# A change to a kernel

A Trainium2 kernel in raw Bass. Each change is traced through the code before it is run; then its result is given, and at the end why.

## The inputs

From the reference program:

~~~python
D_MODEL = 1024
BATCH = 1
SEQ = 256
DEPTH = 1
D_MIX = D_MODEL
D_POOL = D_MIX // 2
POOL_WINDOWS = (2, 4, 8, 16)
N_POOL_GROUPS = len(POOL_WINDOWS)
POOL_GROUP = D_POOL // N_POOL_GROUPS
D_ATTN = D_MIX - D_POOL
HEAD_DIM = 64
N_HEADS = D_ATTN // HEAD_DIM
DILATED_PATTERNS = ((128, 1), (512, 4), (2048, 16))
Q_BLOCK = 128
N_EXPERTS = 32
TOP_K = 4
D_EXPERT = D_MODEL
SWIGLU_LIMIT = 7.0
SWIGLU_ALPHA = 1.702
EPS = 1e-5
NEG_INF = -1e30
kernel_name = 'hybrid_pool_dilated_attn_moe'
_drawn_inputs = setup_inputs
def setup_inputs(seed: int = 0) -> dict:
    key = jax.random.key(seed)
    ks = jax.random.split(key, 14)
    f32 = jnp.float32
    d_in = D_POOL + 3 * D_ATTN
    nrm = lambda k, shape, scale: jax.random.normal(k, shape, f32) * scale
    return {
        'x': nrm(ks[0], (BATCH, SEQ, D_MODEL), 1.0),
        'g_mix': 1.0 + nrm(ks[1], (DEPTH, D_MODEL), 0.02),
        'w_in': nrm(ks[2], (DEPTH, D_MODEL, d_in), D_MODEL ** -0.5),
        'w_pool': nrm(ks[3], (DEPTH, N_POOL_GROUPS, POOL_GROUP, POOL_GROUP), POOL_GROUP ** -0.5),
        'pool_scale': 1.0 + nrm(ks[4], (DEPTH, D_POOL), 0.02),
        'w_out': nrm(ks[5], (DEPTH, D_MIX, D_MODEL), D_MIX ** -0.5),
        'g_ffn': 1.0 + nrm(ks[6], (DEPTH, D_MODEL), 0.02),
        'w_router': nrm(ks[7], (DEPTH, D_MODEL, N_EXPERTS), D_MODEL ** -0.5),
        'b_router': nrm(ks[8], (DEPTH, N_EXPERTS), 0.01),
        'w_gu': nrm(ks[9], (DEPTH, N_EXPERTS, D_MODEL, 2 * D_EXPERT), D_MODEL ** -0.5),
        'b_gu': nrm(ks[10], (DEPTH, N_EXPERTS, 2 * D_EXPERT), 0.01),
        'w_down': nrm(ks[11], (DEPTH, N_EXPERTS, D_EXPERT, D_MODEL), D_EXPERT ** -0.5),
        'b_down': nrm(ks[12], (DEPTH, N_EXPERTS, D_MODEL), 0.01),
        'g_final': 1.0 + nrm(ks[13], (D_MODEL,), 0.02),
    }
def setup_inputs(seed=0):
    import zlib
    import numpy as np
    out = dict(_drawn_inputs(seed))
    spreads = {}
    factors = {'b_gu': 8.0, 'b_down': 8.0, 'g_final': 2.745}
    for name, (base, spread) in spreads.items():
        noise = np.random.default_rng([zlib.crc32(name.encode()), seed]).standard_normal(out[name].shape)
        drawn = base * np.exp(spread * noise) if base else spread * noise
        out[name] = __import__('jax').numpy.asarray(drawn.astype(out[name].dtype))
    for name, factor in factors.items():
        out[name] = (out[name] * factor).astype(out[name].dtype)
    return out
~~~

## The kernel

This version passes the check below. Parts that the changes do not touch are left out, as marked.

~~~python
from contextlib import ExitStack
import concourse.bass as bass
import numpy as np
from concourse import mybir
F32 = mybir.dt.float32
F32R = mybir.dt.float32r
I32 = mybir.dt.int32
U32 = mybir.dt.uint32
ALU = mybir.AluOpType
ACT = mybir.ActivationFunctionType
AX = mybir.AxisListType
P = 128
T, D = 256, 1024
TT = T // P
DC = D // P
DP = 512
DA = 512
H, HD = 8, 64
WINDOWS = (2, 4, 8, 16)
PATTERNS = ((128, 1), (512, 4), (2048, 16))
E, K, FE = 32, 4, 1024
LIMIT, ALPHA, EPS = 7.0, 1.702, 1e-5
NEG = -1e30
SLOTS = 64
PAD = 16
N_IN = DP + 3 * DA
UW = 2048
RAW = 6
GU_U, DN_U = 4, 2
EARLY = RAW - GU_U
ITER_U = 2 * (GU_U + DN_U)
PRE_U = GU_U
# ... lines 33 to 39 stand in the diff
def constants():
    c = np.zeros((P, N_CONST), np.float32)
    def put(name, a):
        lo, hi = _AT[name]
        c[:a.shape[0], lo:hi] = a
    r = np.arange(P)
    put("ident", np.eye(P))
    put("earlier", r[:, None] < r[None, :])
    put("ones", np.ones((P, P)))
    put("stack", np.concatenate([np.eye(SLOTS)] * 2))
# ... lines 50 to 56 stand in the diff
    put("count1", seen[P:])
    put("invcount", np.tile(np.concatenate([1.0 / np.minimum(np.arange(PAD) + 1.0, w) for w in WINDOWS]), (P, 1)))
    return c
def hybrid_layer(nc, x, g_mix, w_in, w_pool, pool_scale, w_out, g_ffn, w_router, b_router,
                 w_gu, b_gu, w_down, b_down, g_final, consts, out):
    KB = 1024
    with ExitStack() as ctx:
        def sem(name):
            return ctx.enter_context(nc.semaphore(name))
# ... lines 66 to 68 left out
        def at(name, shape, dt, off):
            size = 4
            for s in shape[1:]:
                size *= s
            assert off + size <= arena_bytes, (name, off, size)
            return nc.alloc_sbuf_tensor_at(name, shape, dt, offset=base + off)
        raw = at("raw", [P, RAW, 2, UW], F32, 0)
        h2 = at("h2", [P, TT, D], F32, 96 * KB)
        gu = at("gu", [P, FE], F32, 128 * KB)
        gate = at("gate", [P, DC, SLOTS], F32, 132 * KB)
        sig = at("sig", [P, DC, SLOTS], F32, 134 * KB)
        lin = at("lin", [P, DC, SLOTS], F32, 136 * KB)
        actT = at("actT", [P, 2, DC, SLOTS], F32, 138 * KB)
# ... lines 82 to 89 stand in the diff
        gfin = at("gfin", [P, D], F32, 120 * KB)
        wout = at("wout", [P, DC, D], F32, 64 * KB)
        wsp = [at(f"wsp{n}", [P, 2, UW], F32R, off * KB) for n, off in enumerate((112, 158))]
        xr = at("xr", [P, TT, D], F32, 96 * KB)
        hTh = at("hTh", [P, DC, T], F32R, 104 * KB)
# ... lines 95 to 105 left out
        W = PAD + T
# ... lines 107 to 110 left out
        wrt = at("wrt", [P, DC, E], F32, 141 * KB)
# ... lines 112 to 119 left out
        onehot = at("onehot", [P, TT, K, E], F32, 128 * KB)
        weighted = at("weighted", [P, TT, K, E], F32, 129 * KB)
        top = [0]
        def small(name, shape, dt=F32):
            size = 4
            for s in shape[1:]:
                size *= s
            top[0] += (size + 31) // 32 * 32
            return at(name, shape, dt, top[0] - (size + 31) // 32 * 32)
        top[0] = 198 * KB + 4 * TT * H * (HD + 1)
        cst = small("cst", [P, N_CONST])
        brt = small("brt", [P, E])
        vecT = small("vecT", [P, 2 * DC + 4])
        ssq = small("ssq", [P, TT])
        inv = small("inv", [P, TT])
        rs = small("rs", [P, TT])
        mxs = small("mxs", [P, 2, H])
        nmx = small("nmx", [P, 2, H])
        rden = small("rden", [P, 2, H])
        scrap = small("scrap", [P, 1])
        top[0] = 198 * KB
        lg = small("lg", [P, TT, E])
        v8 = small("v8", [P, TT, 8])
        i8 = small("i8", [P, TT, 8], U32)
        i4 = small("i4", [P, TT, K])
        nv1 = small("nv1", [P, TT])
        e4 = small("e4", [P, TT, K])
        s4 = small("s4", [P, TT])
        r4 = small("r4", [P, TT])
        g4 = small("g4", [P, TT, K])
        mask = small("mask", [P, TT, E])
        comb = small("comb", [P, TT, E])
        rank1 = small("rank1", [P, TT, E])
        rank = small("rank", [P, TT, E])
        most = small("most", [P, 1])
        over = small("over", [P, 4])
# ... lines 156 to 163 stand in the diff
        GU = (0, 2)
        Y = (4, 5)
        M = (6, 7)
        def c_(name, rows=P):
            lo, hi = _AT[name]
            return cst[0:rows, lo:hi]
        def bc(ap, *dims):
            return ap.broadcast_to(list(dims))
        x_loaded = [sem(f"x_loaded{t}") for t in range(TT)]
        raw_loaded = [sem(f"raw_loaded{s}") for s in range(RAW)]
        win_loaded = [sem(f"win_loaded{c}") for c in range(DC)]
        const_loaded, vec_loaded, wout_loaded = sem("const_loaded"), sem("vec_loaded"), sem("wout_loaded")
        wpool_loaded, router_loaded = sem("wpool_loaded"), sem("router_loaded")
        bgu_loaded, bdown_loaded = sem("bgu_loaded"), sem("bdown_loaded")
        gffn_loaded, gfin_loaded = sem("gffn_loaded"), sem("gfin_loaded")
        out_weighted, out_ready = sem("out_weighted"), [sem(f"out_ready{t}") for t in range(TT)]
        stored = sem("stored")
        squares, inv_ready, rstd_ready, scaled = sem("squares"), sem("inv_ready"), sem("rstd_ready"), sem("scaled")
        dve_step, pool_step = sem("dve_step"), sem("pool_step")
        vec_turned, vec_ready = sem("vec_turned"), sem("vec_ready")
        x_turned, hTh_ready, hTl_ready = sem("x_turned"), sem("hTh_ready"), sem("hTl_ready")
        win_high, win_low, ymix_dve = sem("win_high"), sem("win_low"), sem("ymix_dve")
        u_summed, qk_summed = sem("u_summed"), sem("qk_summed")
        win_used, q_ready, k_ready, u_ready, v_ready = (
            sem("win_used"), sem("q_ready"), sem("k_ready"), sem("u_ready"), sem("v_ready"))
        windows_summed, means_ready = sem("windows_summed"), sem("means_ready")
        pads_ready, pooled_ready, ypool_done, ypool_ready = (
            sem("pads_ready"), sem("pooled_ready"), sem("ypool_done"), sem("ypool_ready"))
        scores, masked, max_ready, exp_done, probs = (
            sem("scores"), sem("masked"), sem("max_ready"), sem("exp_done"), sem("probs"))
        probs_turned, prT_act, prT_dve, attended, yat_ready, yat_turned, ymix_ready = (
            sem("probs_turned"), sem("prT_act"), sem("prT_dve"), sem("attended"), sem("yat_ready"),
            sem("yat_turned"), sem("ymix_ready"))
        half_added = sem("half_added")
        projected, h2_turned, h2T_act, h2T_dve, logits = (
            sem("projected"), sem("h2_turned"), sem("h2T_act"), sem("h2T_dve"), sem("logits"))
        top_ready, exp4_done, mask_ready, ranked, comb_ready, comb_turned = (
            sem("top_ready"), sem("exp4_done"), sem("mask_ready"), sem("ranked"), sem("comb_ready"),
            sem("comb_turned"))
# ... lines 203 to 215 stand in the diff
        def landed(n):
            return (n // RAW + 1) * 16
        block = ctx.enter_context(nc.Block())
        @block.sync
        def _(sp):
            for t in range(TT):
                sp.dma_start(acc[:, t, :], x[0, t * P:(t + 1) * P, :]).then_inc(x_loaded[t], 16)
            sp.dma_start(cst[:], consts).then_inc(const_loaded, 16)
# ... lines 224 to 233 stand in the diff
            sp.dma_start(gffn[:], g_ffn.broadcast_to([P, D])).then_inc(gffn_loaded, 16)
            sp.wait_ge(ysc_zeroed, 1)
            for h in range(2):
                sp.dma_start(ysc[h * SLOTS:h * SLOTS + E, 0, :], b_down[0, :, h * 512:(h + 1) * 512]).then_inc(bdown_loaded, 16)
            def load(e, first, slot_unit):
                s = slot_unit % RAW
                dst = raw[:, s].rearrange("p r n -> p (r n)")
                if first < GU_U:
                    src = w_gu[0, bass.ds(e, 1), 2 * first * P:2 * (first + 1) * P, :].rearrange(
                        "a (p r) n -> p (a r n)", r=2)
                else:
                    u = first - GU_U
                    src = w_down[0, bass.ds(e, 1), 4 * u * P:4 * (u + 1) * P, :].rearrange(
                        "a (p r) n -> p (a r n)", r=4)
                sp.dma_start(dst, src).then_inc(raw_loaded[s], 16)
            for c in range(PRE_U):
                sp.wait_ge(win_low, 2 * c + 2)
                load(0, c, c)
            sp.wait_ge(projected, 3)
            for k in range(EARLY):
                load(1, k, PRE_U + k)
            sp.wait_ge(rounds_ready, 1)
            last_pair = sp.snap(sp.value_load(further[0:1, 0:1], min_val=0, max_val=T // SLOTS - 1) * PAIRS + (PAIRS - 1))
            sp.dma_start(gfin[:], g_final.rearrange("(a n) -> a n", a=1).broadcast_to([P, D])).then_inc(gfin_loaded, 16)
            def iteration(i, last):
                a = pair_of(i) * 2
                nxt = pair_of(i + 1) * 2
                for k in range(EARLY, ITER_U + (0 if last else EARLY)):
# ... lines 262 to 264 left out
                    sp.wait_ge(unit_used, i * ITER_U + PRE_U + at_ - RAW + 1)
# ... lines 266 to 275 left out
            with sp.Fori(0, last_pair) as i:
                iteration(i, False)
            iteration(last_pair, True)
            for t in (1, 0):
                sp.wait_ge(out_ready[t], 1)
                sp.dma_start(out[0, t * P:(t + 1) * P, :], outs[:, t, :]).then_inc(stored, 16)
            sp.wait_ge(stored, 16 * TT)
        @block.gpsimd
        def _(pool):
# ... lines 285 to 289 left out
            pool.memset(uT[:, :, 0:PAD], 0.0).then_inc(pads_ready, 1)
            pool.memset(vau[:, :, :, HD:HD + 1], 1.0).then_inc(pads_ready, 1)
            pool.memset(ysc[:, 0, :], 0.0).then_inc(ysc_zeroed, 1)
# ... lines 293 to 295 left out
            link(pool.tensor_tensor(wsA[:, :, 1:W], uT[:, :, 1:W], uT[:, :, 0:W - 1], ALU.add))
            link(pool.tensor_tensor(wsB[:, 1:4, 3:W], wsA[:, 1:4, 3:W], wsA[:, 1:4, 1:W - 2], ALU.add))
            link(pool.tensor_tensor(wsA[:, 2:4, 7:W], wsB[:, 2:4, 7:W], wsB[:, 2:4, 3:W - 4], ALU.add))
            pool.tensor_tensor(wsB[:, 3:4, 15:W], wsA[:, 3:4, 15:W], wsA[:, 3:4, 7:W - 8], ALU.add).then_inc(windows_summed, 1)
            pool.wait_ge(windows_summed, 1)
            pool.wait_ge(win_used, DC)
            for g, w in enumerate(WINDOWS):
                ins = pool.tensor_tensor(mixT[:, 4 + g, 0:PAD], (wsA, wsB)[g % 2][:, g, PAD:2 * PAD],
                                         c_("invcount")[:, g * PAD:(g + 1) * PAD], ALU.mult)
            link(ins)
            pool.wait_ge(means_ready, 1)
            pool.tensor_tensor(mixT[:, 4:8, :], mixT[:, 4:8, :], uT[:, :, PAD:W], ALU.subtract).then_inc(pooled_ready, 1)
            pool.wait_ge(projected, 3)
            pool.memset(comb2[:], 0.0).then_inc(comb2_zeroed, 1)
# ... lines 310 to 330 stand in the diff
        @block.scalar
        def _(act):
            act.dma_start(vecs[0:DC, :], g_mix.rearrange("a (c p) -> (a c) p", p=P)).then_inc(vec_loaded, 16)
            act.dma_start(vecs[DC:DC + 4, :], pool_scale.rearrange("a (c p) -> (a c) p", p=P)).then_inc(vec_loaded, 16)
            act.dma_start(vecs[DC + 4:2 * DC + 4, :], g_ffn.rearrange("a (c p) -> (a c) p", p=P)).then_inc(vec_loaded, 16)
            act.wait_ge(const_loaded, 16)
            act.activation(scrap[:], c_("ones")[:, 0:1], ACT.Sqrt)
# ... lines 338 to 343 left out
            def win_part(c):
# ... lines 345 to 347 left out
                act.activation(wsp[c % 2][:, 0, :], raw[:, c // 2, c % 2, :], ACT.Copy).then_inc(win_high, 1)
            win_part(0)
            act.wait_ge(vec_ready, 1)
            for b in range(4):
                act.wait_ge(x_turned, b + 1)
                for c in (2 * b, 2 * b + 1):
                    ins = act.activation(hTh[:, c, :], ps[:, b, (c % 2) * T:(c % 2 + 1) * T], ACT.Copy,
                                         scale=vecT[:, c:c + 1])
# ... lines 356 to 359 left out
            act.activation(uT[:, :, PAD:W], ps[:, 4:6, :].rearrange("p a (b t) -> p (a b) t", b=2),
                           ACT.Copy).then_inc(u_ready, 1)
            act.wait_ge(qk_summed, 1)
            act.activation(qT[:].rearrange("p c t -> p (c t)"), ps[:, 0:2, :].rearrange("p a b -> p (a b)"),
                           ACT.Copy).then_inc(q_ready, 1)
            def exps(tile, pr, sm):
                act.wait_ge(max_ready, tile + 1)
                for s in range(H):
                    ins = act.activation(pr[:, s, :], sm[:, s, :], ACT.Exp, bias=nmx[:, tile, s:s + 1])
# ... lines 369 to 371 left out
            for g, w in enumerate(WINDOWS):
                ins = act.activation(mixT[:, 4 + g, PAD:T], (wsA, wsB)[g % 2][:, g, 2 * PAD:W], ACT.Copy, scale=1.0 / w)
# ... lines 374 to 376 left out
            for g in range(4):
                ins = act.activation(mixT[:, g, :], ps[:, 6 + g // 2, (g % 2) * T:(g % 2 + 1) * T], ACT.Copy,
                                     scale=vecT[:, DC + g:DC + g + 1])
            ins.then_inc(ypool_ready, 1)
            exps(1, pr0, sm0)
            for n in (0, 2, 4):
                act.wait_ge(probs_turned, n + 1)
                act.activation(prT[:, 4 * n:4 * n + 4, :].rearrange("p a b -> p (a b)"), ps[:, 4 + n % 4, :],
                               ACT.Copy).then_inc(prT_act, 1)
            act.wait_ge(yat_turned, 1)
            act.activation(mixT[:, 4:6, :].rearrange("p a b -> p (a b)"), ps[:, 6, :], ACT.Copy).then_inc(ymix_ready, 1)
            def sum_squares(t):
                act.wait_ge(added, 1 + t)
                act.activation(junk2[t][:], acc[:, t, :], ACT.Square, accum_out=ssq[:, t:t + 1]).then_inc(squares, 1)
            def turned_scaled(t):
                act.wait_ge(h2_turned, 2 * t + 1)
                for c in range(4):
                    ins = act.activation(h2T[:, c, t * P:(t + 1) * P], ps[:, 4 + 2 * t, c * P:(c + 1) * P], ACT.Copy,
                                         scale=vecT[:, DC + 4 + c:DC + 5 + c])
# ... lines 396 to 405 left out
            act.activation(scrap[:], c_("ones")[:, 0:1], ACT.Exp)
            act.wait_ge(top_ready, 1)
            for t in range(TT):
                act.activation(e4[:, t, :], v8[:, t, 0:K], ACT.Exp, bias=nv1[:, t:t + 1],
                               accum_out=s4[:, t:t + 1]).then_inc(exp4_done, 1)
            def gather_copy(job, count):
                act.wait_ge(gathered, count)
                act.activation(xT[:, 4 * job:4 * job + 4].rearrange("p c e s -> p (c e s)"),
                               ps[:, M[job], :], ACT.Copy).then_inc(xT_ready, 1)
            def gu_copy(e, half, used):
                act.wait_ge(unit_used, used)
                if not isinstance(e, int):
                    act.wait_ge(gu_turned, e)
                act.activation(gu[:], ps[:, GU[half]:GU[half] + 2, :].rearrange("p a b -> p (a b)"),
                               ACT.Copy).then_inc(gu_copied, 1)
            def sigmoid(e):
                act.wait_ge(gate_clipped, e + 1)
# ... lines 423 to 432 stand in the diff
            act.wait_ge(rounds_ready, 1)
            last_pair = act.snap(act.value_load(further[0:1, 0:1], min_val=0, max_val=T // SLOTS - 1) * PAIRS + (PAIRS - 1))
            sigmoid(0)
            def used(i, k):
                return i * ITER_U + (PRE_U + k)
            def iteration(i, last):
# ... lines 439 to 443 left out
                y_copy(i, 0, used(i, 6))
                if not last:
                    gu_copy(i * 2 + 2, 0, used(i, 10))
                    sigmoid(i * 2 + 2)
                    y_copy(i, 1, used(i, 12))
# ... lines 449 to 456 stand in the diff
            for t in range(TT):
                act.wait_ge(added, last_pair * 4 + 6 + TT + 2 * t)
                act.activation(junk3[t][:], acc[:, t, :], ACT.Square, accum_out=ssq[:, t:t + 1]).then_inc(squares, 1)
            for t in range(TT):
# ... lines 461 to 464 left out
            act.activation(outs[:, 0, :], outs[:, 0, :], ACT.Copy, scale=rs[:, 0:1]).then_inc(out_ready[0], 1)
        @block.vector
        def _(dve):
# ... lines 468 to 473 left out
            dve.tensor_scalar(neg0[:], c_("count0"), 0.0, NEG, ALU.is_equal, ALU.mult)
            link(dve.tensor_scalar(neg1[:], c_("count1"), 0.0, NEG, ALU.is_equal, ALU.mult))
            dve.wait_ge(squares, 2)
            link(dve.tensor_scalar(inv[:], ssq[:], 1.0 / D, EPS, ALU.mult, ALU.add))
            dve.reciprocal(inv[:], inv[:]).then_inc(inv_ready, 1)
            dve.wait_ge(rstd_ready, 1)
            for t in range(TT):
                dve.tensor_scalar(xr[:, t, :], acc[:, t, :], rs[:, t:t + 1], None, ALU.mult).then_inc(scaled, 1)
# ... lines 482 to 484 left out
            def win_rest(c):
                dve.wait_ge(win_high, c + 1)
                dve.tensor_tensor(wsp[c % 2][:, 1, :], raw[:, c // 2, c % 2, :], wsp[c % 2][:, 0, :].bitcast(F32),
                                  ALU.subtract).then_inc(win_low, 1)
            win_rest(0)
            for b in range(4):
                dve.wait_ge(hTh_ready, b + 1)
                for c in (2 * b, 2 * b + 1):
                    ins = dve.scalar_tensor_tensor(
                        out=hTl[:, c, :], in0=ps[:, b, (c % 2) * T:(c % 2 + 1) * T], scalar=vecT[:, c:c + 1],
                        in1=hTh[:, c, :].bitcast(F32), op0=ALU.mult, op1=ALU.subtract)
# ... lines 496 to 505 left out
            def mask_and_max(n, sm, bank, neg, keys):
                dve.wait_ge(scores, n + 1)
                dve.scalar_tensor_tensor(
                    out=sm[:], in0=ps[:, bank:bank + H * keys // 512, :].rearrange("p a (b k) -> p (a b) k", k=keys),
                    scalar=HD ** -0.5, in1=bc(neg[:].rearrange("p (a k) -> p a k", a=1), P, H, keys),
                    op0=ALU.mult, op1=ALU.add).then_inc(masked, 1)
                dve.wait_ge(masked, n + 1)
                link(dve.tensor_reduce(mxs[:, n, :], sm[:], AX.X, ALU.max))
                dve.tensor_scalar(nmx[:, n, :], mxs[:, n, :], -1.0, None, ALU.mult).then_inc(max_ready, 1)
            def times_count(n, pr, count, keys):
                dve.wait_ge(exp_done, n + 1)
                dve.tensor_tensor(pr[:], pr[:], bc(c_(count).rearrange("p (a k) -> p a k", a=1), P, H, keys),
                                  ALU.mult).then_inc(probs, 1)
# ... lines 519 to 538 left out
            def add_mixer(t, lo, hi, count):
                dve.wait_ge(projected, count)
# ... lines 541 to 549 left out
            def inverse_tile(t, count):
                dve.wait_ge(squares, count + 1)
                link(dve.tensor_scalar(inv[:, t:t + 1], ssq[:, t:t + 1], 1.0 / D, EPS, ALU.mult, ALU.add))
                dve.reciprocal(inv[:, t:t + 1], inv[:, t:t + 1]).then_inc(inv_ready, 1)
            def normalise(t):
                dve.wait_ge(rstd_ready, t + 2)
                dve.scalar_tensor_tensor(out=h2[:, t, :], in0=acc[:, t, :], scalar=rs[:, t:t + 1], in1=gffn[:],
                                         op0=ALU.mult, op1=ALU.mult).then_inc(scaled, 1)
            def top(t):
                dve.wait_ge(logits, t + 1)
                link(dve.scalar_tensor_tensor(out=lg[:, t, :], in0=ps[:, t, 0:E], scalar=rs[:, t:t + 1],
                                              in1=brt[:], op0=ALU.mult, op1=ALU.add))
                link(dve.max(v8[:, t, :], lg[:, t, :]))
                link(dve.max_index(i8[:, t, :], v8[:, t, :], lg[:, t, :]))
            add_mixer(0, 0, 2, 1).then_inc(added, 1)
# ... lines 565 to 570 left out
            add_mixer(1, 1, 2, 3).then_inc(added, 1)
# ... lines 572 to 576 left out
            dve.tensor_scalar(nv1[:], v8[:, :, 0], -1.0, None, ALU.mult).then_inc(top_ready, 1)
            link(dve.tensor_copy(i4[:], i8[:, :, 0:K]))
            link(dve.tensor_tensor(onehot[:].rearrange("p t k e -> p (t k) e"),
                                   bc(c_("experts").rearrange("p (a e) -> p a e", a=1), P, TT * K, E),
                                   bc(i4[:].rearrange("p t (k a) -> p (t k) a", a=1), P, TT * K, E), ALU.is_equal))
            dve.tensor_reduce(mask[:], onehot[:].rearrange("p t k e -> p t e k"), AX.X, ALU.add).then_inc(mask_ready, 1)
            dve.wait_ge(exp4_done, 2)
            link(dve.reciprocal(r4[:], s4[:]))
            link(dve.tensor_tensor(g4[:], e4[:], bc(r4[:].rearrange("p (t a) -> p t a", a=1), P, TT, K), ALU.mult))
            link(dve.tensor_tensor(weighted[:].rearrange("p t k e -> p (t k) e"),
                                   onehot[:].rearrange("p t k e -> p (t k) e"),
                                   bc(g4[:].rearrange("p t (k a) -> p (t k) a", a=1), P, TT * K, E), ALU.mult))
            link(dve.tensor_reduce(comb[:], weighted[:].rearrange("p t k e -> p t e k"), AX.X, ALU.add))
            dve.wait_ge(comb2_zeroed, 1)
            for h in range(2):
                ins = dve.tensor_copy(comb2[:, :, h * SLOTS:h * SLOTS + E], comb[:])
            ins.then_inc(comb_ready, 1)
            dve.wait_ge(ranked, 1)
            dve.wait_ge(mask_ready, 1)
# ... lines 596 to 616 stand in the diff
            link(dve.tensor_reduce(nover[:], over[:], AX.X, ALU.add))
            dve.tensor_copy(further[:], nover[:]).then_inc(rounds_ready, 1)
            dve.wait_ge(rounds_ready, 1)
            last_pair = dve.snap(dve.value_load(further[0:1, 0:1], min_val=0, max_val=T // SLOTS - 1) * PAIRS + (PAIRS - 1))
# ... lines 621 to 631 stand in the diff
                dve.wait_ge(gsig_done, e + 1)
                dve.scalar_tensor_tensor(out=actT[:, half], in0=lin[:], scalar=1.0, in1=sig[:], op0=ALU.add,
                                         op1=ALU.mult).then_inc(act_ready, 1)
            def add_scattered(i, job):
# ... lines 636 to 666 stand in the diff
                dve.tensor_tensor(part, ps[:, job, :], part, ALU.add).then_inc(added, 1)
            dve.wait_ge(gfin_loaded, 16)
            inverse_tile(0, 2 * TT)
            dve.wait_ge(added, last_pair * 4 + 8 + TT)
            link(dve.tensor_tensor(outs[:, 1, :], acc[:, 1, :], gfin[:], ALU.mult))
            inverse_tile(1, 2 * TT + 1)
            dve.wait_ge(rstd_ready, 5)
            dve.tensor_scalar(outs[:, 1, :], outs[:, 1, :], rs[:, 1:2], None, ALU.mult).then_inc(out_ready[1], 1)
        @block.tensor
        def _(pe):
            def mm(out_, lhsT, rhs, start=True, stop=True, shared=False):
                return pe.matmul(out_, lhsT, rhs, start=start, stop=stop, skip_group_check=shared)
            def stay_awake(n, bank=3):
                for _ in range(n):
                    mm(ps[:, bank, :], c_("ident"), cst[:, 0:512])
            pe.wait_ge(const_loaded, 16)
            stay_awake(2)
            pe.wait_ge(vec_loaded, 48)
            pe.transpose(ps[:, 7, 0:2 * DC + 4], vecs[:], c_("ident", 2 * DC + 4)[:, 0:2 * DC + 4]).then_inc(vec_turned, 1)
            def turn(src, done):
                for c in range(DC):
                    for t in range(TT):
                        ins = pe.transpose(ps[:, c // 2, (c % 2) * T + t * P:(c % 2) * T + (t + 1) * P],
                                           src[:, t, c * P:(c + 1) * P], c_("ident"))
# ... lines 691 to 694 left out
            def by_channel(c, bank, column):
                wh, wl = wsp[c % 2][:, 0, :], wsp[c % 2][:, 1, :]
                first, last = c == 0, c == DC - 1
                for j in range(4):
                    o = ps[:, bank + j // 2, (j % 2) * T:(j % 2 + 1) * T]
                    cols = slice(column + j * P, column + (j + 1) * P)
                    mm(o, wh[:, cols], hTh[:, c, :], start=first and j % 2 == 0, stop=False, shared=True)
                    mm(o, wh[:, cols], hTl[:, c, :], start=False, stop=False, shared=True)
                    ins = mm(o, wl[:, cols], hTh[:, c, :], start=False, stop=last, shared=True)
# ... lines 704 to 759 left out
            for n in range(6):
# ... lines 761 to 766 left out
                for j in range(4):
                    src = pr0[:, 4 * (n - 4) + j, :] if n >= 4 else pr1[:, 2 * n + j // 2, (j % 2) * P:(j % 2 + 1) * P]
                    ins = pe.transpose(ps[:, 4 + n % 4, j * P:(j + 1) * P], src, c_("ident"))
                ins.then_inc(probs_turned, 1)
            def attend(tile, bank):
                for h in range(H):
                    s = (h % 2) * 4 + h // 2
                    out_ = ps[:, bank + h // 4, (h % 4) * (HD + 1):(h % 4 + 1) * (HD + 1)]
                    for kb in range(tile + 1):
                        src = 2 * s + kb if tile else 2 * H + s
# ... lines 777 to 788 left out
            for j in range(4):
                for t in range(TT):
                    ins = pe.transpose(ps[:, 6 + j // 2, (j % 2) * T + t * P:(j % 2) * T + (t + 1) * P],
                                       yat[:, t, j * P:(j + 1) * P], c_("ident"))
# ... lines 793 to 799 left out
            def turn_tile(t, half):
                for c in range(4 * half, 4 * half + 4):
                    ins = pe.transpose(ps[:, 4 + 2 * t + half, (c % 4) * P:(c % 4 + 1) * P],
                                       acc[:, t, c * P:(c + 1) * P], c_("ident"))
                ins.then_inc(h2_turned, 1)
            def route(t):
                pe.wait_ge(h2T_act, t + 1)
                pe.wait_ge(h2T_dve, t + 1)
                for c in range(DC):
                    ins = mm(ps[:, t, 0:E], h2T[:, c, t * P:(t + 1) * P], wrt[:, c, :], start=c == 0, stop=c == DC - 1)
                ins.then_inc(logits, 1)
            pe.wait_ge(added, 1)
# ... lines 812 to 814 left out
            pe.wait_ge(half_added, 1)
            turn_tile(1, 0)
            pe.wait_ge(router_loaded, 32)
            route(0)
            pe.wait_ge(added, 2)
# ... lines 820 to 826 stand in the diff
            mm(ps[:, 5, E:3 * E], c_("ones"), both, start=False, stop=False, shared=True)
            mm(ps[:, 5, 2 * E:3 * E], c_("ones"), mask[:, 0, :], start=False, shared=True).then_inc(ranked, 1)
            pe.wait_ge(comb_ready, 1)
            for t in range(TT):
                ins = pe.transpose(ps[:, 4, t * P:(t + 1) * P], comb2[:, t, :], c_("ident"))
            ins.then_inc(comb_turned, 1)
            def gather(job):
                for c in range(4 * job, 4 * job + 4):
# ... lines 835 to 848 stand in the diff
                    pe.wait_ge(raw_loaded[s], landed(n))
                for b in range(2):
# ... lines 851 to 857 stand in the diff
                s = k % RAW
                pe.wait_ge(raw_loaded[s], landed(n))
                for r in range(4):
                    m = 4 * u + r
                    for h in range(2):
                        col = r % 2 * D + h * 512
                        ins = mm(ps[h * SLOTS:(h + 1) * SLOTS, Y[half], :], actT[:, half, m, :],
                                 raw[:, s, r // 2, col:col + 512], start=m == 0, stop=m == DC - 1)
                ins.then_inc(unit_used, 1)
            def turn_gu(e):
                pe.wait_ge(gu_copied, e + 1)
                for m in range(DC):
                    ins = pe.transpose(ps[:, M[m // 4], (m % 4) * P:(m % 4 + 1) * P],
                                       gu[:].rearrange("p (u q r) -> p u r q", q=P, r=4)[:, m // 4, m % 4, :], c_("ident"))
                ins.then_inc(gu_turned, 1)
            def scatter(t):
                for h in range(2):
                    rows = slice(h * SLOTS, (h + 1) * SLOTS)
# ... lines 876 to 884 stand in the diff
            gather(1)
            for c in range(DC):
                pe.wait_ge(xT_ready, c // 4 + 1)
                gu_unit(0, c, c // 2, c // 2)
            pe.wait_ge(bdown_loaded, 32)
            pe.wait_ge(ysc_zeroed, 2)
            pe.wait_ge(dispT_zeroed, 1)
            turn_gu(0)
            pe.wait_ge(rounds_ready, 1)
            last_pair = pe.snap(pe.value_load(further[0:1, 0:1], min_val=0, max_val=T // SLOTS - 1) * PAIRS + (PAIRS - 1))
# ... lines 895 to 902 stand in the diff
                        pe.wait_ge(outputs_ready, i * 2 + 1)
                        pe.wait_ge(gate_clipped, i * 2 + 1)
                        pe.wait_ge(up_clipped, i * 2 + 1)
                        scatter(0)
                    if k == 2:
                        pe.wait_ge(added, i * 4 + TT + 2)
# ... lines 909 to 946 stand in the diff
                for u in range(DN_U):
                    down_unit(1, u, n_(10 + u - gap), PRE_U + 10 + u - gap)
                    if u == 0 and not last:
                        pe.wait_ge(gate_clipped, i * 2 + 2)
                        pe.wait_ge(up_clipped, i * 2 + 2)
                        turn_gu(i * 2 + 2)
                    if u == 0 and last:
                        pe.wait_ge(outputs_ready, i * 2 + 2)
                        last_scatter(0)
            def last_scatter(a):
                for t in range(TT):
                    for h in range(2):
                        rows = slice(h * SLOTS, (h + 1) * SLOTS)
                        ins = mm(ps[:, 2 * t + h, :], dispT[rows, a, t, :], ysc[rows, a, :], start=a == 0, stop=a == 1)
                        if a == 1:
                            ins.then_inc(scattered, 1)
            with pe.Fori(0, last_pair) as i:
                iteration(i, False)
            iteration(last_pair, True)
            pe.wait_ge(outputs_ready, last_pair * 2 + 4)
            last_scatter(1)
_INS = ["x", "g_mix", "w_in", "w_pool", "pool_scale", "w_out", "g_ffn", "w_router", "b_router",
        "w_gu", "b_gu", "w_down", "b_down", "g_final"]
def kernel(**inputs):
# ... lines 971 to 974 left out
    for name in _INS + ["consts"]:
        a = np.ascontiguousarray(constants() if name == "consts" else inputs[name])
# ... lines 977 to 982 left out
~~~

## The check

Each version is built for the chip and then run in the instruction-level simulator with its race detector on. The run must end, and the outputs must be finite and agree with the reference within bounds. A version can fail by a data race, a semaphore race, a deadlock, NaN or inf, wrong values, a read of memory that it has not written, or a refusal by the build. The simulator fills memory that was never written with NaN and refuses most reads of bytes that still belong to an earlier tile.

## Change 1, to the kernel above

~~~diff
--- before.py
+++ after.py
@@ -33,7 +33,7 @@
 PAIRS = E // 2
 _AT, _n = {}, 0
 for _name, _w in (("ident", P), ("earlier", P), ("ones", P), ("stack", SLOTS), ("slots", SLOTS), ("experts", E),
-                  ("limits", 4), ("selsrc", E), ("count0", P), ("count1", 2 * P), ("invcount", 4 * PAD)):
+                  ("limits", 4), ("count0", P), ("count1", 2 * P), ("invcount", 4 * PAD)):
     _AT[_name] = (_n, _n + _w)
     _n += _w
 N_CONST = _n
@@ -50,7 +50,6 @@
     put("slots", np.tile(np.arange(SLOTS), (P, 1)))
     put("experts", np.tile(np.arange(E), (P, 1)))
     put("limits", np.tile([SLOTS, 2 * SLOTS, 3 * SLOTS, T], (P, 1)))
-    put("selsrc", np.concatenate([np.eye(E)] * 4))
     diff = np.arange(T)[:, None] - np.arange(T)[None, :]
     seen = sum(((diff >= 0) & (diff % d == 0) & (diff // d <= w // d)).astype(np.float32) for w, d in PATTERNS)
     put("count0", seen[:P, :P])
@@ -82,8 +81,11 @@
         ysc = at("ysc", [P, 2, 512], F32, 146 * KB)
         dispT = at("dispT", [P, 2, TT, P], F32, 156 * KB)
         acc = at("acc", [P, TT, D], F32, 174 * KB)
-        bgu = at("bgu", [2 * E, 2, 512], F32, 182 * KB)
-        disp = at("disp", [P, TT, 2, 2, SLOTS], F32, 186 * KB)
+        bgu = at("bgu", [E, 2 * FE], F32, 182 * KB)
+        disp = at("disp", [P, TT, 2, SLOTS], F32, 186 * KB)
+        biasT = at("biasT", [P, 2 * DC, E], F32, 160 * KB)
+        gated = at("gated", [P, TT, 2, 2, SLOTS], F32, 164 * KB)
+        biased = at("biased", [P, DC, 2, SLOTS], F32, 166 * KB)
         xT = at("xT", [P, DC, 2, SLOTS], F32, 190 * KB)
         outs = at("outs", [P, TT, D], F32, 104 * KB)
         junk3 = [at(f"junk3{t}", [P, D], F32, (112 + 4 * t) * KB) for t in range(TT)]
@@ -156,8 +158,7 @@
         nover = small("nover", [P, 1])
         further = small("further", [P, 1], I32)
         cpair = small("cpair", [P, TT, 2])
-        gslot = small("gslot", [P, 2])
-        sel = small("sel", [P, 2, SLOTS], F32)
+        rpair = small("rpair", [P, TT, 2])
         comb2 = at("comb2", [P, TT, P], F32, 142 * KB)
         assert top[0] <= 198 * KB + 4 * TT * H * (HD + 1)
         ps = ctx.enter_context(nc.psum_tensor("ps", [P, 8, 512], F32))
@@ -203,13 +204,13 @@
         rounds_ready, ysc_zeroed, dispT_zeroed, comb2_zeroed = (
             sem("rounds_ready"), sem("ysc_zeroed"), sem("dispT_zeroed"), sem("comb2_zeroed"))
         unit_used = sem("unit_used")
-        sel_ready, bias_added = sem("sel_ready"), sem("bias_added")
+        bias_turned, biasT_ready, bias_added = sem("bias_turned"), sem("biasT_ready"), sem("bias_added")
         gu_copied, outputs_ready = sem("gu_copied"), sem("outputs_ready")
         gu_turned, gate_clipped, up_clipped = sem("gu_turned"), sem("gate_clipped"), sem("up_clipped")
         sig_done, gsig_done, act_ready = sem("sig_done"), sem("gsig_done"), sem("act_ready")
-        disp_ready, gathered, xT_ready = sem("disp_ready"), sem("gathered"), sem("xT_ready")
-        disp_turned, dispT_ready, slots_gated, gslot_ready = (
-            sem("disp_turned"), sem("dispT_ready"), sem("slots_gated"), sem("gslot_ready"))
+        disp_ready, gated_ready, gathered, xT_ready = (
+            sem("disp_ready"), sem("gated_ready"), sem("gathered"), sem("xT_ready"))
+        pair_copied, disp_turned, dispT_ready = sem("pair_copied"), sem("disp_turned"), sem("dispT_ready")
         scattered, added, pair_taken = sem("scattered"), sem("added"), sem("pair_taken")
         def pair_of(i):
             return i % PAIRS
@@ -224,10 +225,7 @@
             for c in range(DC):
                 sp.dma_start(raw[:, c // 2, c % 2, :], w_in[0, c * P:(c + 1) * P, :]).then_inc(win_loaded[c], 16)
             sp.dma_start(wpool[:], w_pool[0].rearrange("g c d -> c g d")).then_inc(wpool_loaded, 16)
-            for b in range(2):
-                for h in range(2):
-                    sp.dma_start(bgu[b * E:(b + 1) * E, h, :],
-                                 b_gu[0, :, h * FE + b * 512:h * FE + (b + 1) * 512]).then_inc(bgu_loaded, 16)
+            sp.dma_start(bgu[:], b_gu[0]).then_inc(bgu_loaded, 16)
             sp.dma_start(wout[:], w_out[0].rearrange("(c p) n -> p c n", p=P)).then_inc(wout_loaded, 16)
             sp.dma_start(wrt[:], w_router[0].rearrange("(c p) e -> p c e", p=P)).then_inc(router_loaded, 16)
             sp.dma_start(brt[:], b_router.broadcast_to([P, E])).then_inc(router_loaded, 16)
@@ -310,21 +308,8 @@
             pool.memset(dispT[:, 1, :, :], 0.0).then_inc(dispT_zeroed, 1)
             pool.wait_ge(scaled, 2 * TT)
             pool.memset(ysc[:, 1, :], 0.0).then_inc(ysc_zeroed, 1)
-            def select(e, half):
-                src = c_("selsrc")[:, bass.ds(e, 1)]
-                pool.tensor_tensor(sel[:, half, :], bc(src, P, SLOTS), c_("ones")[:, 0:SLOTS],
-                                   ALU.mult).then_inc(sel_ready, 1)
-            select(0, 0)
             pool.wait_ge(rounds_ready, 1)
             last_pair = pool.snap(pool.value_load(further[0:1, 0:1], min_val=0, max_val=T // SLOTS - 1) * PAIRS + (PAIRS - 1))
-            with pool.Fori(0, last_pair) as i:
-                pool.wait_ge(bias_added, i * 2 + 1)
-                select(pair_of(i) * 2 + 1, 1)
-                pool.wait_ge(bias_added, i * 2 + 1)
-                select(pair_of(i + 1) * 2, 0)
-            i = last_pair
-            pool.wait_ge(bias_added, i * 2 + 1)
-            select(pair_of(i) * 2 + 1, 1)
             pool.wait_ge(gfin_loaded, 16)
             pool.wait_ge(added, last_pair * 4 + 6 + TT)
             pool.tensor_tensor(outs[:, 0, :], acc[:, 0, :], gfin[:], ALU.mult).then_inc(out_weighted, 1)
@@ -423,10 +408,8 @@
                 act.activation(sig[:], gate[:], ACT.Sigmoid, scale=ALPHA).then_inc(sig_done, 1)
             def y_copy(i, half, used):
                 act.wait_ge(unit_used, used)
-                act.wait_ge(gslot_ready, i + 1)
                 act.wait_ge(scattered, i * 4 + 4)
-                act.activation(ysc[:, half, :], ps[:, Y[half], :], ACT.Copy,
-                               scale=gslot[:, half:half + 1]).then_inc(outputs_ready, 1)
+                act.activation(ysc[:, half, :], ps[:, Y[half], :], ACT.Copy).then_inc(outputs_ready, 1)
             gather_copy(0, 1)
             gather_copy(1, 2)
             gu_copy(0, 0, PRE_U)
@@ -449,8 +432,7 @@
                 else:
                     act.activation(scrap[:], c_("ones")[:, 0:1], ACT.Sqrt)
                     act.wait_ge(unit_used, used(i, ITER_U - GU_U))
-                    act.wait_ge(gslot_ready, i + 1)
-                    act.activation(ysc[0:SLOTS, 1, :], ps[0:SLOTS, Y[1], :], ACT.Copy, scale=gslot[0:SLOTS, 1:2]).then_inc(outputs_ready, 1)
+                    act.activation(ysc[0:SLOTS, 1, :], ps[0:SLOTS, Y[1], :], ACT.Copy).then_inc(outputs_ready, 1)
             with act.Fori(0, last_pair) as i:
                 iteration(i, False)
             iteration(last_pair, True)
@@ -596,21 +578,29 @@
             link(dve.scalar_tensor_tensor(out=rank1[:], in0=ps[:, 5, 0:TT * E].rearrange("p (t e) -> p t e", t=TT),
                                           scalar=1.0, in1=mask[:], op0=ALU.add, op1=ALU.mult))
             link(dve.tensor_scalar(rank[:], rank1[:], -1.0, None, ALU.add))
-            def build_disp(e):
+            def build_disp(e, count):
+                dve.tensor_copy(cpair[:], comb[:, :, bass.ds(e, 2)])
+                dve.tensor_copy(rpair[:], rank[:, :, bass.ds(e, 2)]).then_inc(pair_copied, 1)
                 for t in range(TT):
                     mine = rank[:, t, bass.ds(e, 2)].rearrange("p (a b) -> p a b", b=1)
-                    for copy in range(2):
-                        ins = dve.tensor_tensor(disp[:, t, :, copy, :],
+                    ins = dve.tensor_tensor(disp[:, t, :, :],
+                                            bc(c_("slots").rearrange("p (a s) -> p a s", a=1), P, 2, SLOTS),
+                                            bc(mine, P, 2, SLOTS), ALU.is_equal)
+                ins.then_inc(disp_ready, 1)
+                dve.wait_ge(pair_copied, count)
+                for t in range(TT):
+                    for a in range(2):
+                        ins = dve.tensor_scalar(gated[:, t, a, :, :],
                                                 bc(c_("slots").rearrange("p (a s) -> p a s", a=1), P, 2, SLOTS),
-                                                bc(mine, P, 2, SLOTS), ALU.is_equal)
-                ins.then_inc(disp_ready, 1)
+                                                rpair[:, t, a:a + 1], cpair[:, t, a:a + 1], ALU.is_equal, ALU.mult)
+                ins.then_inc(gated_ready, 1)
             def next_round(e, count):
-                dve.tensor_copy(cpair[:], comb[:, :, bass.ds(e, 2)])
                 dve.wait_ge(disp_ready, count)
+                dve.wait_ge(pair_copied, count)
                 dve.tensor_scalar(rank[:, :, bass.ds(e, 2)], rank[:, :, bass.ds(e, 2)], -float(SLOTS), None,
                                   ALU.add).then_inc(pair_taken, 1)
             dve.wait_ge(comb_ready, 1)
-            build_disp(0)
+            build_disp(0, 1)
             next_round(0, 1)
             link(dve.tensor_reduce(most[:], ps[:, 5, TT * E:TT * E + E], AX.X, ALU.max))
             link(dve.tensor_scalar(over[:], c_("limits"), most[:, 0:1], None, ALU.is_lt))
@@ -621,11 +611,14 @@
             dve.wait_ge(comb_turned, 1)
             dve.wait_ge(dispT_zeroed, 1)
             dve.tensor_copy(dispT[:, 0, :, :], ps[:, 4, 0:T].rearrange("p (t q) -> p t q", t=TT)).then_inc(outputs_ready, 1)
-            turned = ps[:, M[0]:M[0] + 2, :].rearrange("p a (m x s) -> p (a m) x s", x=2, s=SLOTS)
-            def clip(e):
-                dve.wait_ge(gu_turned, e + 1)
-                dve.tensor_scalar(gate[:], turned[:, :, 0, :], LIMIT, None, ALU.min).then_inc(gate_clipped, 1)
-                dve.tensor_scalar(lin[:], turned[:, :, 1, :], -LIMIT, LIMIT, ALU.max, ALU.min).then_inc(up_clipped, 1)
+            turned = ps[:, M[0]:M[0] + 2, :].rearrange("p a (m s) -> p (a m) s", s=SLOTS)
+            def clip(n, e):
+                dve.wait_ge(gu_turned, n + 1)
+                dve.tensor_tensor(biased[:].rearrange("p m x s -> p (m x) s"), turned,
+                                  bc(biasT[:, :, bass.ds(e, 1)], P, 2 * DC, SLOTS), ALU.add).then_inc(bias_added, 1)
+                dve.wait_ge(bias_added, n + 1)
+                dve.tensor_scalar(gate[:], biased[:, :, 0, :], LIMIT, None, ALU.min).then_inc(gate_clipped, 1)
+                dve.tensor_scalar(lin[:], biased[:, :, 1, :], -LIMIT, LIMIT, ALU.max, ALU.min).then_inc(up_clipped, 1)
             def swiglu(e, half):
                 dve.wait_ge(sig_done, e + 1)
                 dve.tensor_tensor(sig[:], gate[:], sig[:], ALU.mult).then_inc(gsig_done, 1)
@@ -636,31 +629,32 @@
                 dve.wait_ge(scattered, i * 4 + job + 1)
                 part = acc[:, job // 2, (job % 2) * 512:(job % 2 + 1) * 512]
                 dve.tensor_tensor(part, ps[:, M[job % 2], :], part, ALU.add).then_inc(added, 1)
-            clip(0)
+            dve.wait_ge(bias_turned, 1)
+            dve.tensor_copy(biasT[:].rearrange("p m e -> p (m e)"), ps[:, 7, :]).then_inc(biasT_ready, 1)
+            dve.wait_ge(biasT_ready, 1)
+            clip(0, 0)
             def iteration(i, last):
                 swiglu(i * 2, 0)
                 for job in range(4):
                     add_scattered(i, job)
                 dve.wait_ge(disp_turned, i + 1)
                 dve.tensor_copy(dispT[:].rearrange("p a t q -> p (a t q)"), ps[:, M[0], :]).then_inc(dispT_ready, 1)
-                dve.wait_ge(slots_gated, i + 1)
-                dve.tensor_copy(gslot[:], ps[:, M[1], 0:2]).then_inc(gslot_ready, 1)
+                mine = dve.snap(pair_of(i) * 2)
                 if not last:
                     dve.wait_ge(pair_taken, i + 1)
                     e = dve.snap(pair_of(i + 1) * 2)
-                    build_disp(e)
+                    build_disp(e, i + 2)
                     next_round(e, i + 2)
-                clip(i * 2 + 1)
+                clip(i * 2 + 1, mine + 1)
                 swiglu(i * 2 + 1, 1)
                 if not last:
-                    clip(i * 2 + 2)
+                    clip(i * 2 + 2, e)
             with dve.Fori(0, last_pair) as i:
                 iteration(i, False)
             iteration(last_pair, True)
             dve.wait_ge(unit_used, (last_pair + 1) * ITER_U)
-            dve.wait_ge(gslot_ready, last_pair + 1)
             dve.wait_ge(scattered, last_pair * 4 + 4)
-            dve.tensor_scalar(ysc[SLOTS:P, 1, :], ps[SLOTS:P, Y[1], :], gslot[SLOTS:P, 1:2], None, ALU.mult).then_inc(outputs_ready, 1)
+            dve.tensor_copy(ysc[SLOTS:P, 1, :], ps[SLOTS:P, Y[1], :]).then_inc(outputs_ready, 1)
             for job in range(4):
                 dve.wait_ge(scattered, last_pair * 4 + job + 5)
                 part = acc[:, job // 2, (job % 2) * 512:(job % 2 + 1) * 512]
@@ -820,7 +814,13 @@
             turn_tile(1, 1)
             stay_awake(1)
             route(1)
-            stay_awake(3)
+            pe.wait_ge(bgu_loaded, 16)
+            for m in range(DC):
+                for h in range(2):
+                    col = 2 * m + h
+                    src = bgu[:, h * FE:(h + 1) * FE].rearrange("e (u q r) -> e u r q", q=P, r=4)[:, m // 4, m % 4, :]
+                    ins = pe.transpose(ps[:, 7, col * E:(col + 1) * E], src, c_("ident", E)[:, 0:E])
+            ins.then_inc(bias_turned, 1)
             pe.wait_ge(mask_ready, 1)
             both = mask[:].rearrange("p t e -> p (t e)")
             mm(ps[:, 5, 0:2 * E], c_("earlier"), both, stop=False, shared=True)
@@ -835,14 +835,8 @@
                     for t in range(TT):
                         ins = mm(ps[:, M[job], (c % 4) * P:(c % 4 + 1) * P],
                                  h2[:, t, :].rearrange("p (k q r) -> p k r q", q=P, r=2)[:, c // 2, c % 2, :],
-                                 disp[:, t, :, 0, :], start=t == 0, stop=t == TT - 1)
+                                 disp[:, t, :, :], start=t == 0, stop=t == TT - 1)
                 ins.then_inc(gathered, 1)
-            def bias(half):
-                for b in range(2):
-                    for h in range(2):
-                        ins = mm(ps[h * SLOTS:(h + 1) * SLOTS, GU[half] + b, :], sel[b * E:(b + 1) * E, half, :],
-                                 bgu[b * E:(b + 1) * E, h, :], stop=False)
-                ins.then_inc(bias_added, 1)
             def gu_unit(half, c, n, k):
                 s, r = k % RAW, c % 2
                 if r == 0:
@@ -851,7 +845,7 @@
                     for h in range(2):
                         col = h * FE + b * 512
                         ins = mm(ps[h * SLOTS:(h + 1) * SLOTS, GU[half] + b, :], xT[:, c, half, :],
-                                 raw[:, s, r, col:col + 512], start=False, stop=c == DC - 1)
+                                 raw[:, s, r, col:col + 512], start=c == 0, stop=c == DC - 1)
                 if r == 1:
                     ins.then_inc(unit_used, 1)
             def down_unit(half, u, n, k):
@@ -876,9 +870,6 @@
                     for a in range(2):
                         ins = mm(ps[:, M[h], :], dispT[rows, a, t, :], ysc[rows, a, :], start=a == 0, stop=a == 1)
                     ins.then_inc(scattered, 1)
-            pe.wait_ge(sel_ready, 1)
-            pe.wait_ge(bgu_loaded, 64)
-            bias(0)
             pe.wait_ge(disp_ready, 1)
             pe.wait_ge(scaled, 2 * TT)
             gather(0)
@@ -895,8 +886,6 @@
             def iteration(i, last):
                 def n_(k):
                     return i * ITER_U + PRE_U + k
-                pe.wait_ge(sel_ready, i * 2 + 2)
-                bias(1)
                 for k in range(DC):
                     gu_unit(1, k, n_(k // 2), PRE_U + k // 2)
                     if k == 1:
@@ -909,38 +898,28 @@
                         scatter(1)
                     if k == 3:
                         pe.wait_ge(added, i * 4 + TT + 3)
+                        pe.wait_ge(gated_ready, i + 1)
                         for a in range(2):
                             for t in range(TT):
                                 ins = pe.transpose(ps[:, M[0], (2 * a + t) * P:(2 * a + t + 1) * P],
-                                                   disp[:, t, a, :, :].rearrange("p c s -> p (c s)"), c_("ident"))
+                                                   gated[:, t, a, :, :].rearrange("p c s -> p (c s)"), c_("ident"))
                         ins.then_inc(disp_turned, 1)
-                    if k == 4:
-                        pe.wait_ge(added, i * 4 + TT + 4)
-                        pe.wait_ge(pair_taken, i + 1)
-                        for a in range(2):
-                            for t in range(TT):
-                                ins = mm(ps[:, M[1], a:a + 1],
-                                         disp[:, t, a, :, :].rearrange("p c s -> p (c s)"),
-                                         cpair[:, t, a:a + 1], start=t == 0, stop=t == TT - 1)
-                        ins.then_inc(slots_gated, 1)
                 pe.wait_ge(act_ready, i * 2 + 1)
                 down_unit(0, 0, n_(4), PRE_U + 4)
                 if not last:
                     pe.wait_ge(disp_ready, i + 2)
                     pe.wait_ge(dispT_ready, i + 1)
                     gather(0)
-                    pe.wait_ge(gslot_ready, i + 1)
+                    pe.wait_ge(added, i * 4 + TT + 4)
                     gather(1)
                     pe.wait_ge(xT_ready, i * 2 + 4)
                 else:
                     pe.wait_ge(dispT_ready, i + 1)
-                    pe.wait_ge(gslot_ready, i + 1)
+                    pe.wait_ge(added, i * 4 + TT + 4)
                 turn_gu(i * 2 + 1)
                 down_unit(0, 1, n_(5), PRE_U + 5)
                 gap = GU_U if last else 0
                 if not last:
-                    pe.wait_ge(sel_ready, i * 2 + 3)
-                    bias(0)
                     for k in range(DC):
                         gu_unit(0, k, n_(6 + k // 2), PRE_U + 6 + k // 2)
                 pe.wait_ge(act_ready, i * 2 + 2)
~~~

### Trace

**Step 1. The hunks, in order.**
- Constants: `selsrc` removed; later offsets in `cst` shift by 32.
- SBUF: `bgu` becomes [32, 2048] at 182 KB; `disp` loses its copy axis; new `biasT` (160 KB), `gated` (164 KB), `biased` (166 KB).
- Small tensors: `gslot`, `sel` out; `rpair` in.
- Semaphores: `sel_ready`, `slots_gated`, `gslot_ready` out; `bias_turned`, `biasT_ready`, `gated_ready`, `pair_copied` in.
- SP: one DMA for `bgu`, 16 on `bgu_loaded`.
- Pool: `select` and its loop removed.
- ACT: both `ysc` copies lose the scale and the `gslot_ready` wait.
- DVE `build_disp`: copies `cpair`, `rpair`; writes `disp`, `gated`.
- DVE `clip`: adds `biasT` to banks 6 and 7 into `biased`, then clips.
- DVE: copies `ps[:, 7, :]` into `biasT` before `clip(0, 0)`; `gslot` copy removed; final `ysc` write is a plain copy.
- PE: 16 transposes of `bgu` into bank 7 replace `stay_awake(3)`.
- PE: `gather` reads the new `disp`; `bias` removed; `gu_unit` has `start=c == 0`.
- PE loop: `sel_ready` waits removed; transposes read `gated`; `added` waits replace `gslot_ready` waits.

**Step 2. SBUF extents.** `bgu` is 2048 × 4 = 8 KB, 182 to 190 KB, ending where `xT` starts. `disp` is 256 × 4 = 1 KB, 186 to 187 KB. They overlap on partitions 0 to 31. Is the `disp` write ordered after the last `bgu` read? The transposes precede the matmul carrying `.then_inc(ranked, 1)`. The Trainium skill, "TensorE: Matmul & The Clock Gate", states that matmuls start and end in program order, and that a transpose is a matmul. DVE passes `dve.wait_ge(ranked, 1)` before `build_disp(0, 1)`, which closes the overlap. `biasT` (160–162), `gated` (164–166) and `biased` (166–170) are disjoint and lie in `wsp1`, whose readers finish long before `ranked`. Whether a tensor in the left-out lines occupies 186 to 190 KB during the early `bgu` DMA cannot be read here.

**Step 3. Legality.** Each new transpose takes 32 partitions × 128 elements with step 4 and writes 128 partitions × 32 fp32 columns: 16 × 32 = 512 columns, one bank. The `gated` instruction has two fp32 pointer scalars. The bias add has one PSUM input. `N_CONST` becomes 996, so `cst[:, 0:512]` stays inside. No printed operand breaks a stated rule.

**Step 4. Bank 7 before the bias transposes.** `turn_tile(1, 1)` writes bank 4 + 2 + 1 = 7. `route(1)` waits `h2T_act` 2 and `h2T_dve` 2, and the new transposes follow `route(1)`. `pe.wait_ge(bgu_loaded, 16)` matches the single DMA. The printed waits free the bank for the new write.

**Step 5. Bank 7 after the bias transposes.** The reader is `dve.tensor_copy(biasT[:]..., ps[:, 7, :]).then_inc(biasT_ready, 1)`, behind `dve.wait_ge(bias_turned, 1)`. The next writer is `gather(1)`, with `M[1] = 7`, c = 4..7, columns 0 to 511: the whole bank. Does PE wait for the copy?

PE's waits between the transposes and `gather(1)`:
- `mask_ready` 1 and `comb_ready` 1, both raised by DVE before `build_disp`.
- `disp_ready` 1, raised in the middle of `build_disp(0, 1)`.
- `scaled` 4, raised by `normalise`.

The hunk ends with `gather(0)` and the next printed line is `gather(1)`, with nothing between them. The only wait on `biasT_ready` is `dve.wait_ge(biasT_ready, 1)`, on DVE itself.

After `disp_ready` reaches 1, DVE still runs four `gated` instructions, the `rank` update, the `most`, `over`, `nover` and `further` chain, a `value_load` and the `dispT` copy from bank 4. Only then does it read bank 7. PE meanwhile runs 8 matmuls into bank 6 and 8 into bank 7. In the other direction, DVE waits on neither `gathered` nor `xT_ready` before its copy.

So PE's write and DVE's read of the same bytes have no semaphore chain either way. ACT's `gather_copy(1, 2)` reads the same bank, also unordered against the DVE copy. The Trainium skill, "PSUM — Partial Sum Buffer", states that two engines on one bank and quadrant collide with no arbitration, reads against reads included. This is a data race, met once before the expert loop.

**Step 6. `build_disp` and `next_round`.** `pair_copied` rises once per call: call 1 waits 1, trip 0 waits 2, trip 7 waits 9, trip 14 waits 16. It sits on the `rpair` copy, issued after the `cpair` copy. `next_round` waits `disp_ready` and `pair_copied` before it lowers `rank`, so both readers of `rank` are covered. In trip i, `gated` is rewritten after `dve.wait_ge(disp_turned, i + 1)`, which PE raises on its last transpose of `gated`. PE's `gated_ready` i + 1 is met by the build before the trip. The counts agree.

**Step 7. `clip`.** `bias_added` now rises once per clip, n = 0, 1, 2, … 31, and is waited at n + 1. Group index in `turned` is 2m + x, and the `biasT` column is `2 * m + h`; both use the `(u q r)` split, so feature 512u + 4q + r lines up. Experts: `clip(0, 0)`; trip 0 uses 1 and 2; trip 14 uses 29 and 30; the last trip uses 31. PE reuses banks 6 and 7 after `gate_clipped` and `up_clipped`, which follow `dve.wait_ge(bias_added, n + 1)`, so the PSUM read is complete by then.

**Step 8. Waits that left with `bias` and `gslot`.**
- `gu_unit(1, 0)` opens banks 2 and 3; the previous ACT copy is covered by `pe.wait_ge(gu_copied, e + 1)` in `turn_gu(i * 2 + 1)` of the prior trip. Banks 0 and 1 are covered by `turn_gu(i * 2)`, and at first use by `mask_ready`, which follows `top`.
- `start=c == 0` for h = 0 and h = 1 falls on partitions 0–63 and 64–127, different quadrants, so neither group clears the other's bits.
- `gather(1)` in the loop waits `added` 4i + 6: 6 in trip 0, 62 in trip 14. That is job 3, the last read of bank 7.
- `y_copy` keeps `scattered` 4i + 4. The last ACT write of `ysc[0:SLOTS, 1, :]` waits `unit_used` at `used(i, 8)`, raised by matmuls after `scatter(1)`.

Inside the loop these hold, and no wait names a removed semaphore.

**Step 9. Weighing.** The build should accept the kernel, since nothing in step 3 is illegal. The counts in steps 6 to 8 give no hang and no ambiguous wait. The missing order in step 5 holds on every schedule and comes before the first expert trip. A corrupted `biasT` and wrong values would come only downstream of it. The forecast is that the race detector stops the run at bank 7, between `gather(1)` and the `biasT` copy.

Verdict before the run: it fails with a data race (chance of passing: 4 in 100).

### Result

The version failed with a data race.

~~~text
PsumBankConflict: PSUM bank conflict (core 0): DVE READ(ps) and the earlier PE WRITE(ps) both use PSUM bank 7, partitions 0-31, and nothing orders them: the earlier instruction is PE instruction #531 and engine DVE is only synchronized with PE instructions through #517.
Prior Instruction I-1576 :  PE Matmult out=[dt.float32@ps_set+3840:[[4096, 128], [1, 128]]] in=[dt.float32@disp_60_set+128:[[256, 128], [1, 128]], dt.float32@h2_50_set+1792:[[2048, 128], [2, 128]]] start_tensor_calc=False stop_tensor_calc=True tile_size=(128, 128) tile_position=(0, 0) 
Current Instruction I-803 : DVE TensorCopy wait:S[bias_turned]>=1 out=[dt.float32@biasT_61_set:[[512, 128], [1, 512]]] in=[dt.float32@ps_set+3584:[[4096, 128], [1, 512]]]  update:S[biasT_ready]++1
~~~

## Trying a fix

Step 5 found this fault. PE #531 is `gather(1)` at c = 6, t = 1: offset 3840 is bank 7, column 256, and `disp` starts at 128. DVE I-803 is the `biasT` copy, synchronized only through #517. PE needs a wait on `biasT_ready` before that gather.

~~~diff
--- before.py
+++ after.py
@@ -874,4 +874,5 @@
             pe.wait_ge(scaled, 2 * TT)
             gather(0)
+            pe.wait_ge(biasT_ready, 1)
             gather(1)
             for c in range(DC):
~~~

The wait puts the whole DVE read before PE's write to bank 7, and ACT's later read follows through `gathered`. DVE reaches its copy on `bias_turned`, `comb_turned` and `dispT_zeroed`, none of which needs `gather(1)`, so no cycle is visible. The single increment gives an exact count. The remaining risk is a hidden fault in the expert loop, or a left-out tensor overlapping `biased`; steps 6 to 8 make the former unlikely. Chance of passing: 88 in 100.

The patched version passed the check.

The pass confirms that `pe.wait_ge(biasT_ready, 1)` before `gather(1)` closes the bank 7 conflict, and the check found no second fault; the patched version was not run on a chip. The patch cures the fault and keeps the whole change. It gives up the overlap of `gather(1)` with DVE's work up to the copy. Moving the copy and its `bias_turned` wait before `build_disp(0, 1)` would let `disp_ready` carry the order; no run tested that.

## Why change 1 failed

The rule that decides the case comes from the Trainium skill, "PSUM — Partial Sum Buffer": two engines on one bank and quadrant need a semaphore between them. In the original kernel DVE did not read bank 7 at this point, and ACT's read waited on `gathered`.

A chip is exposed too, depending on timing (not run): overlapping accesses raise `PSUM_COLLISION`, and a copy that comes after the gather fills `biasT` with gathered activations.

The trace in hindsight. Step 5 decided it: it listed PE's waits up to `gather(1)` and found none on `biasT_ready`. The counts recompute: `N_CONST` 996, `pair_copied` 16 and `added` 62 in trip 14. Step 4 rested on left-out lines, since the increments of `h2T_act` and `h2T_dve` are not printed. Step 8 did too, for the calls of `top`. The patched version keeps `bgu`, `disp` and the expert loop unchanged, so its pass settles step 2's doubt about 186 to 190 KB, and steps 6 to 8, for the check only.

To carry over. When a change parks a result in a PSUM bank for another engine to copy out later, find the next matmul into that bank and check that, before it, PE waits for an increment raised by the copy or ordered after it. The reader's wait on the producer orders only the first write.
